# A change to a kernel

A Trainium2 kernel in Tile. Each change is traced through the code before it is run; then its result is given, and at the end why.

## The inputs

From the reference program:

~~~python
D_MODEL = 1024
BATCH = 1
SEQ = 256
DEPTH = 2
GRID_W = 64
CTX_LEN = 256
N_MOD = 9
D_FF = 2816
N_BRANCH = 4
BRANCH_WIDTH = D_MODEL // 2
GLA_HEADS = 4
GLA_DV = BRANCH_WIDTH // GLA_HEADS
GLA_DK = GLA_DV // 2
GLA_RANK = 16
GLA_NORMALIZER = 16.0
GLA_CHUNK = 64
SGU_GROUPS = 4
SGU_GC = BRANCH_WIDTH // SGU_GROUPS
SGU_CHUNK = 128
FNET_GROUPS = 4
FNET_GC = BRANCH_WIDTH // FNET_GROUPS
CONV_TAPS = 3
EPS = 1e-6
IN_SIZES = (GLA_HEADS * GLA_DK, GLA_HEADS * GLA_DK, BRANCH_WIDTH, BRANCH_WIDTH, 2 * GLA_RANK,
            BRANCH_WIDTH, BRANCH_WIDTH, BRANCH_WIDTH, BRANCH_WIDTH, BRANCH_WIDTH, BRANCH_WIDTH)
COL_Q = GLA_HEADS * GLA_DK
COL_K = 2 * GLA_HEADS * GLA_DK
COL_V = COL_K + BRANCH_WIDTH
COL_R = COL_V + BRANCH_WIDTH
COL_A = COL_R + 2 * GLA_RANK
IN_WIDTH = COL_A + 6 * BRANCH_WIDTH
kernel_name = 'hybrid_gla_sgu_fnet_conv_dit_block'
_drawn_inputs = setup_inputs
def setup_inputs(seed: int = 0) -> dict:
    key = jax.random.key(seed)
    ks = jax.random.split(key, 22)
    def nrm(k, shape, scale):
        return scale * jax.random.normal(k, shape, jnp.float32)
    return {
        'x': nrm(ks[0], (BATCH, SEQ, D_MODEL), 1.0),
        'c': nrm(ks[1], (BATCH, D_MODEL), 1.0),
        'ctx': nrm(ks[2], (BATCH, CTX_LEN, D_MODEL), 1.0),
        'c_ctx': nrm(ks[3], (D_MODEL,), 1.0),
        'w_ada': nrm(ks[4], (DEPTH, D_MODEL, N_MOD * D_MODEL), 0.5 * D_MODEL ** -0.5),
        'b_ada': nrm(ks[5], (DEPTH, N_MOD * D_MODEL), 0.02),
        'g_norm': 1.0 + nrm(ks[6], (DEPTH, 3, D_MODEL), 0.05),
        'w_ff1': nrm(ks[7], (DEPTH, 2, D_MODEL, D_FF), D_MODEL ** -0.5),
        'w_ff3': nrm(ks[8], (DEPTH, 2, D_MODEL, D_FF), D_MODEL ** -0.5),
        'w_ff2': nrm(ks[9], (DEPTH, 2, D_FF, D_MODEL), D_FF ** -0.5),
        'w_in': nrm(ks[10], (DEPTH, D_MODEL, IN_WIDTH), D_MODEL ** -0.5),
        'w_gla_a2': nrm(ks[11], (DEPTH, 2, GLA_RANK, GLA_HEADS * GLA_DK), GLA_RANK ** -0.5),
        'b_gla_a2': 2.0 + nrm(ks[12], (DEPTH, 2, GLA_HEADS * GLA_DK), 0.1),
        'g_gla_norm': 1.0 + nrm(ks[13], (DEPTH, GLA_HEADS, GLA_DV), 0.05),
        'w_sgu': nrm(ks[14], (DEPTH, SGU_GROUPS, SGU_CHUNK, SGU_CHUNK), 0.5 * SGU_CHUNK ** -0.5),
        'b_sgu': 1.0 + nrm(ks[15], (DEPTH, SGU_GROUPS, SGU_CHUNK), 0.1),
        'w_conv': nrm(ks[16], (DEPTH, CONV_TAPS, BRANCH_WIDTH), CONV_TAPS ** -0.5),
        'w_branch': nrm(ks[17], (DEPTH, N_BRANCH, BRANCH_WIDTH, D_MODEL), BRANCH_WIDTH ** -0.5),
        'w_gate': nrm(ks[18], (DEPTH, N_BRANCH, D_MODEL, D_MODEL), D_MODEL ** -0.5),
        'b_gate': nrm(ks[19], (DEPTH, N_BRANCH, D_MODEL), 0.02),
        'w_out': nrm(ks[20], (DEPTH, D_MODEL, D_MODEL), D_MODEL ** -0.5),
        'g_final': 1.0 + nrm(ks[21], (D_MODEL,), 0.05),
    }
def setup_inputs(seed=0):
    import zlib
    import numpy as np
    out = dict(_drawn_inputs(seed))
    spreads = {}
    factors = {'b_gla_a2': 53.184, 'g_gla_norm': 7.203, 'b_gate': 8.0, 'w_gla_a2': 8.0, 'b_sgu': 2.702}
    for name, (base, spread) in spreads.items():
        noise = np.random.default_rng([zlib.crc32(name.encode()), seed]).standard_normal(out[name].shape)
        drawn = base * np.exp(spread * noise) if base else spread * noise
        out[name] = jnp.asarray(drawn.astype(out[name].dtype))
    for name, factor in factors.items():
        out[name] = (out[name] * factor).astype(out[name].dtype)
    return out
~~~

## The kernel

This version passes the check below.

~~~python
from contextlib import ExitStack
import concourse.bass as bass
import concourse.tile as tile
from concourse import mybir
from concourse._compat import with_exitstack
F32 = mybir.dt.float32
F32R = mybir.dt.float32r
U8 = mybir.dt.uint8
AF = mybir.ActivationFunctionType
ALU = mybir.AluOpType
D = 1024
KT = 8
FT = 22
PARTS = [(0, 8), (8, 7), (15, 7)]
LAT = (0, 256)
CTX = (256, 256)
BOTH = (0, 512)
EPS = 1e-6
RING = 4
RAW = 3
EVERY = (30 * 512, 36 * 256)
ADA_TAGS = ["gx", "gy", "gf", "gq"]
class _Unit:
    def __init__(self, chunks, fn):
        self.chunks = chunks
        self.fn = fn
class _Program:
    CAP = {"w": RAW, "ada": 2, "ada0": 4}
    def __init__(self, nc, pool):
        self.nc, self.pool = nc, pool
        self.units = []
        self.side = []
        self.nada = 0
        self.wait = False
        self.work, self.every = 0, 0
    def add(self, chunks, fn):
        self.units.append(_Unit(chunks, fn))
    def fetch(self, spec):
        nc, pool = self.nc, self.pool
        kind, src = spec
        n = src.free_size()
        if kind == "w":
            raw = pool.tile([128, 1024], F32, tag="raw", name="raw", bufs=RAW)
        else:
            tag = ADA_TAGS[self.nada % len(ADA_TAGS)]
            self.nada += 1
            raw = pool.tile([128, 1024], F32, tag=tag, name="ada_raw")
        nc.sync.dma_start(out=raw[:, :n], in_=src)
        return raw, n
    def split(self, raw, n):
        nc, pool = self.nc, self.pool
        hi = pool.tile([128, 1024], F32R, tag="whi", name="whi", bufs=RING)
        lo = pool.tile([128, 1024], F32R, tag="wlo", name="wlo", bufs=RING)
        nc.scalar.copy(hi[:, :n], raw[:, :n])
        nc.vector.tensor_tensor(lo[:, :n], raw[:, :n], hi[:, :n].bitcast(F32), ALU.subtract)
        return hi, lo
    def tick(self, force=False):
        if not force and self.work < self.every:
            return
        self.work = 0
        while self.side:
            try:
                next(self.side[0])
                return
            except StopIteration:
                self.side.pop(0)
    def drain(self):
        while self.side:
            self.tick(True)
    def ahead(self, need=-1):
        while True:
            while self.nf < len(self.flat):
                uj, spec = self.flat[self.nf]
                kind = spec[0]
                if uj > need and self.fetched[kind] >= self.CAP[kind]:
                    break
                if kind == "w" and self.fetched[kind] >= RAW:
                    break
                self.fetched[kind] += 1
                self.raws.append(self.fetch(spec))
                self.nf += 1
            if self.ns >= self.nf:
                return
            uj, spec = self.flat[self.ns]
            kind = spec[0]
            if kind == "w":
                if self.held >= (1 if self.wait and uj > need else RING):
                    return
                self.held += 1
                self.fetched["w"] -= 1
                t = self.split(*self.raws[self.ns])
            else:
                t = self.raws[self.ns][0]
            self.raws[self.ns] = None
            self.got.setdefault(uj, []).append(t)
            self.ns += 1
    def release(self):
        self.held -= 1
        self.freed += 1
        self.ahead()
    def run(self):
        self.flat = [(ui, s) for ui, u in enumerate(self.units) for s in u.chunks]
        self.got, self.raws, self.nf, self.ns, self.held = {}, [], 0, 0, 0
        self.fetched = dict.fromkeys(self.CAP, 0)
        for ui, u in enumerate(self.units):
            self.ahead(ui)
            self.freed = 0
            u.fn(*self.got.pop(ui, []))
            for kind, _ in u.chunks[self.freed:]:
                if kind == "w":
                    self.held -= 1
                else:
                    self.fetched[kind] -= 1
@with_exitstack
def kernel_body(ctx: ExitStack, tc: tile.TileContext, I, out: bass.AP):
    nc = tc.nc
    V, S, G, T = nc.vector, nc.scalar, nc.gpsimd, nc.tensor
    cp = ctx.enter_context(tc.tile_pool(name="const", bufs=1))
    pool = ctx.enter_context(tc.tile_pool(name="work", bufs=1))
    ps = ctx.enter_context(tc.tile_pool(name="ps", bufs=1, space=bass.MemoryType.PSUM))
    dr = ctx.enter_context(tc.tile_pool(name="dr", bufs=1, space=bass.MemoryType.DRAM))
    P = _Program(nc, pool)
    def mm_ps(name="mm"):
        return ps.tile([128, 512], F32, tag="mm", name=name, bufs=5)
    def sm_ps(name="sm"):
        return ps.tile([128, 512], F32, tag="sm", name=name, bufs=3)
    def tmp(name="tmp"):
        return pool.tile([128, 512], F32, tag="tmp", name=name, bufs=5)
    def const(name, shape, eng=S):
        t = cp.tile(shape, F32, tag=name, name=name)
        eng.dma_start(out=t, in_=I[name])
        return t
    x = pool.tile([128, KT, 512], F32, tag="x", name="x")
    cvec = const("cvec", [128, KT, 2])
    ident = const("ident", [128, 128])
    gnorm = const("gnorm", [128, 6, KT])
    bada = const("bada", [128, 2, 72])
    ones = cp.tile([128, 128], F32, tag="ones", name="ones")
    V.memset(ones, 1.0)
    mhalf = cp.tile([128, 16], F32, tag="mhalf", name="mhalf")
    V.memset(mhalf, -0.5)
    cond = cp.tile([128, KT, 32], F32, tag="cond", name="cond")
    V.memset(cond, 0.0)
    S.activation(out=cond[:, :, 0:2], in_=cvec, func=AF.Silu)
    for s in range(2):
        S.dma_start(out=x[:, 4 * s:4 * s + 4, :], in_=I["xT"][:, 4 * s:4 * s + 4, :])
    K_ = {}
    def late_consts():
        K_["qscale"] = const("qscale", [128, 1], G)
        K_["bgla"] = const("bgla", [128, 2, 4], G)
        K_["ggla"] = const("ggla", [128, 2, 4], G)
        K_["bgate"] = const("bgate", [128, 2, 4, KT], G)
        K_["wconv"] = const("wconv", [128, 2, 3, 4], G)
        K_["gfin"] = const("gfin", [128, KT], G)
        maskf = pool.tile([128, 7, 128], F32, tag="gk", name="maskf")
        G.dma_start(out=maskf, in_=I["masks"])
        K_["masks"] = cp.tile([128, 7, 128], U8, tag="masks", name="masks")
        G.tensor_copy(K_["masks"], maskf)
        K_["cs128"] = const("cs128", [128, 256], G)
        K_["c256"] = const("c256", [128, 2, 256], G)
        K_["s256"] = const("s256", [128, 2, 256], G)
    mods = [cp.tile([128, 72, 2], F32, tag=f"mods{l}", name=f"mods{l}") for l in range(2)]
    ada = {}
    def finish_mod(l, m, ns):
        dst = mods[l][:, 8 * m:8 * m + 8, 0:ns]
        if m in (1, 4, 7):
            g = gnorm[:, 3 * l + m // 3, :]
            V.scalar_tensor_tensor(dst, dst, 1.0, g.unsqueeze(2).to_broadcast([128, KT, ns]), ALU.add, ALU.mult)
        elif m in (2, 8):
            V.tensor_scalar(dst, dst, 0.5, None, ALU.mult)
    def ada_first(m, kt):
        def fn(raw):
            if kt == 0:
                ada["ps"] = sm_ps("ada")
            acc = ada["ps"]
            for j in range(4):
                T.matmul(acc[32 * j:32 * j + 32, 0:256], lhsT=cond[:, kt, :],
                         rhs=raw[:, 256 * j:256 * j + 256], start=(kt == 0), stop=(kt == KT - 1))
            if kt == KT - 1:
                ev = tmp("ada_ev")[:, 0:256]
                S.copy(ev, acc[:, 0:256])
                tr = sm_ps("ada_t")
                for u in range(2):
                    T.transpose(tr[:, 128 * u:128 * u + 128], ev[:, 128 * u:128 * u + 128], ident)
                V.tensor_tensor(
                    mods[0][:, 8 * m:8 * m + 8, :].rearrange("p (j u) v -> p u j v", u=2),
                    tr[:, 0:256].rearrange("p (u j w) -> p u j w", u=2, j=4)[:, :, :, 0:2],
                    bada[:, 0, 8 * m:8 * m + 8].rearrange("p (j u) -> p u j", u=2).unsqueeze(3)
                    .to_broadcast([128, 2, 4, 2]),
                    ALU.add,
                )
                finish_mod(0, m, 2)
        return [("ada0", I["wada0"][kt * 128:(kt + 1) * 128, m * 1024:(m + 1) * 1024])], fn
    def load_cond():
        cb = pool.tile([128, 4, 1024], F32, tag="m", name="condb")
        nc.sync.dma_start(out=cb[:, 0:2, :], in_=I["condb"])
        ada["c"] = cb
    def silu_cond():
        cb = ada["c"]
        S.activation(out=cb[:, 0:2, :], in_=cb[:, 0:2, :], func=AF.Silu)
        ada["junk"] = pool.tile([128, 1024], F32, tag="ga", name="junk")
    def ada_unit(l, m, d):
        ns = 1 if l == 1 and m > 4 else 2
        def fn(raw):
            for st in range(ns):
                V.scalar_tensor_tensor(ada["junk"], raw, 1.0, ada["c"][:, st, :],
                                       ALU.mult, ALU.mult, accum_out=mods[l][:, 8 * m + d, st:st + 1])
            if d == KT - 1:
                dst = mods[l][:, 8 * m:8 * m + 8, 0:ns]
                V.tensor_tensor(dst, dst, bada[:, l, 8 * m:8 * m + 8].unsqueeze(2).to_broadcast([128, KT, ns]), ALU.add)
                finish_mod(l, m, ns)
        return [("ada", I["wadaT"][9 * l + m - 2, d])], fn
    def mod(l, m, d, st):
        return mods[l][:, 8 * m + d, st:st + 1]
    def w3(w, nk=KT):
        return w.rearrange("p (k c) -> p k c", c=128)
    def passes(acc, c, w, rhs, k0, nk, first, last, mode="all"):
        c0, cw = c
        hi, lo = w3(w[0]), w3(w[1])
        ops = []
        for k in range(nk):
            xh, xl = rhs(k)
            if mode in ("all", "hi"):
                ops.append((hi[:, k0 + k, :], xh))
            if mode in ("all", "lo"):
                ops.append((hi[:, k0 + k, :], xl))
            if mode in ("all", "hi"):
                ops.append((lo[:, k0 + k, :], xh))
        n = len(ops)
        for i, (a, b) in enumerate(ops):
            T.matmul(acc[:, c0:c0 + cw], lhsT=a, rhs=b[:, c0:c0 + cw],
                     start=bool(first and i == 0), stop=bool(last and i == n - 1))
            P.work += cw
            if i % 3 == 2:
                P.tick()
    st8 = {}
    def hsrc(k):
        return st8["hh"][:, k, :], st8["hl"][:, k, :]
    def split(dst_hi, dst_lo, src, c=BOTH):
        a, b = c[0], c[0] + c[1]
        S.copy(dst_hi[:, a:b], src[:, a:b])
        V.tensor_tensor(dst_lo[:, a:b], src[:, a:b], dst_hi[:, a:b].bitcast(F32), ALU.subtract)
    def gtile(name):
        return (pool.tile([128, 512], F32R, tag="ghi", name=name + "h", bufs=8),
                pool.tile([128, 512], F32R, tag="glo", name=name + "l", bufs=8))
    def new_sq():
        st8["sq"] = pool.tile([128, 512], F32, tag="sq", name="sq", bufs=1)
    def add_sq(d, c, eng=G):
        a, b = c[0], c[0] + c[1]
        x, sq = st8["x"], st8["sq"]
        if d == 0:
            S.activation(out=sq[:, a:b], in_=x[:, d, a:b], func=AF.Square)
            return
        t = tmp("sqt")
        S.activation(out=t[:, a:b], in_=x[:, d, a:b], func=AF.Square)
        (eng if d < KT - 1 else V).tensor_tensor(sq[:, a:b], sq[:, a:b], t[:, a:b], ALU.add)
    def new_h():
        st8["hh"] = pool.tile([128, KT, 512], F32R, tag="hh", name="hh", bufs=1)
        st8["hl"] = pool.tile([128, KT, 512], F32R, tag="hl", name="hl", bufs=1)
    class Norm:
        def __init__(self, l, m):
            self.l, self.m = l, m
            self.p, self.t, self.r, self.ready = {}, {}, None, set()
        def ms(self, c):
            c0 = c[0]
            p = self.p[c] = sm_ps("ms")
            for u in range(2):
                T.matmul(p[:, u:u + 1], lhsT=st8["sq"][:, c0 + 128 * u:c0 + 128 * u + 128],
                         rhs=ones[:, 0:1], start=True, stop=True)
            ms = self.r = pool.tile([128, 16], F32, tag="ms", name="ms", bufs=2)
            V.tensor_scalar(ms[:, 0:2], p[:, 0:2], 1.0 / D, EPS, ALU.mult, ALU.add)
            G.tensor_tensor(ms[:, 2:4], ms[:, 0:2], mhalf[:, 0:2], ALU.pow)
        def diag(self):
            ms = self.r
            dg = self.dg = tmp("dg")[:, 0:256].rearrange("p (u i) -> p u i", u=2)
            V.tensor_tensor(dg, ident.unsqueeze(1).to_broadcast([128, 2, 128]),
                            ms[:, 2:4].unsqueeze(2).to_broadcast([128, 2, 128]), ALU.mult)
        def bc(self, c):
            T.matmul(self.p[c][:, 256:512], lhsT=ones, rhs=self.dg.rearrange("p u i -> p (u i)"),
                     start=True, stop=True)
            return self.p[c][:, 256:512]
        def scaled(self, c):
            l, m, st = self.l, self.m, c[0] // 256
            a, b = c[0], c[0] + c[1]
            bc = self.bc(c)
            ts_ = self.t[c] = []
            for d in range(KT):
                if d % 2 == 0:
                    t2 = tmp("hn")
                t = t2[:, 256 * (d % 2):256 * (d % 2) + 256]
                V.scalar_tensor_tensor(t, st8["x"][:, d, a:b], mod(l, m + 1, d, st), bc, ALU.mult, ALU.mult)
                ts_.append(t)
        def high(self, c):
            l, m, st = self.l, self.m, c[0] // 256
            a, b = c[0], c[0] + c[1]
            if c not in self.t:
                self.scaled(c)
            self.ready.add(c)
            for d in range(KT):
                S.activation(out=st8["hh"][:, d, a:b], in_=self.t[c][d], func=AF.Identity,
                             bias=mod(l, m, d, st), scale=1.0)
        def low(self, c):
            l, m, st = self.l, self.m, c[0] // 256
            a, b = c[0], c[0] + c[1]
            for d in range(KT):
                t, hh = self.t[c][d], st8["hh"][:, d, a:b].bitcast(F32)
                if d % 2:
                    S.activation(out=t, in_=t, func=AF.Identity, bias=mod(l, m, d, st), scale=1.0)
                    G.tensor_tensor(st8["hl"][:, d, a:b], t, hh, ALU.subtract)
                else:
                    V.scalar_tensor_tensor(st8["hl"][:, d, a:b], t, mod(l, m, d, st), hh, ALU.add, ALU.subtract)
    def head_group(ws, accs, streams, done):
        N = st8["norm"]
        for c in streams:
            if c == LAT:
                if LAT not in N.ready:
                    if LAT not in N.t:
                        N.ms(LAT)
                        N.diag()
                    N.high(LAT)
                if CTX not in streams:
                    N.low(LAT)
            for i, (w, acc) in enumerate(zip(ws, accs)):
                passes(acc, c, w, hsrc, 0, KT, True, False, "hi")
                if c == LAT and CTX in streams:
                    if i == 0:
                        N.low(LAT)
                    elif i == 1:
                        N.ms(CTX)
                        N.diag()
                    elif i == 2:
                        N.high(CTX)
                        N.low(CTX)
            for i, (w, acc) in enumerate(zip(ws, accs)):
                passes(acc, c, w, hsrc, 0, KT, False, True, "lo")
                done(i, c)
                if c == streams[-1]:
                    P.release()
    def tail_group(ds_, ws, rhs, nk, streams, gate, after, nxt):
        N = st8["norm"] = nxt
        for c in streams:
            for i, (d, w) in enumerate(zip(ds_, ws)):
                p = mm_ps()
                passes(p, c, w, rhs, 0, nk, True, True)
                if c == CTX and i == 0:
                    new_h()
                    N.ms(LAT)
                residual(p, d, c, gate)
                add_sq(d, c)
                after(d, c)
                if c == CTX:
                    if i == 0:
                        N.diag()
                        P.release()
                    elif i == 1:
                        N.high(LAT)
                    else:
                        P.release()
                        P.release()
                elif c == streams[-1]:
                    P.release()
        if CTX not in streams:
            new_h()
    def residual(acc, d, c, gate):
        streams = [LAT, CTX] if c == BOTH else [c]
        x = st8["x"]
        for s in streams:
            a, b = s[0], s[0] + s[1]
            V.scalar_tensor_tensor(x[:, d, a:b], acc[:, a:b], gate(d, s[0] // 256), x[:, d, a:b],
                                   ALU.mult, ALU.add)
    def add_ffn(l, s, m, streams, after, weave, nxt):
        rng = BOTH if len(streams) == 2 else LAT
        a, b = rng[0], rng[0] + rng[1]
        gs = {}
        def gate(d, st):
            return mod(l, m + 2, d, st)
        def glu(f, p1, p3):
            sg = tmp("sg")
            S.activation(out=sg[:, a:b], in_=p1[:, a:b], func=AF.Silu)
            g = tmp("g")
            V.tensor_tensor(g[:, a:b], sg[:, a:b], p3[:, a:b], ALU.mult)
            gs[f] = gtile("g")
            split(*gs[f], g, rng)
        def w(name, f):
            return ("w", I[name][l, s, f])
        def head(*ws):
            accs = [mm_ps() for _ in ws]
            def done(i, c):
                if c == streams[-1] and i % 2:
                    glu(i // 2, accs[i - 1], accs[i])
            head_group(ws, accs, streams, done)
        def up(f):
            def fn(w1, w3_):
                p1, p3 = mm_ps(), mm_ps()
                passes(p1, rng, w1, hsrc, 0, KT, True, True)
                P.release()
                passes(p3, rng, w3_, hsrc, 0, KT, True, True)
                glu(f, p1, p3)
            return fn
        def down(d, f0, nf, last):
            def fn(w2):
                p = mm_ps()
                passes(p, rng, w2, lambda k: gs[f0 + k], 0, nf, True, True)
                residual(p, d, rng, gate)
                if last:
                    add_sq(d, rng)
                    after(d, rng)
            return fn
        def tail(ds_, f0, nf):
            def fn(*ws):
                tail_group(ds_, ws, lambda k: gs[f0 + k], nf, streams, gate, after, nxt)
            return fn
        for pi, (f0, nf) in enumerate(PARTS):
            fs = list(range(f0, f0 + nf))
            if pi == 0:
                P.add([w(n, f) for f in (0, 1) for n in ("w1", "w3")], head)
                if l == 0 and s == 0:
                    P.add([], late_consts)
                if l == 0:
                    P.add([], silu_cond)
                weave("up0")
                fs = fs[2:]
            for f in fs:
                P.add([w("w1", f), w("w3", f)], up(f))
                weave("up" if pi else "up0")
            lastp = pi == len(PARTS) - 1
            def w2c(d):
                return ("w", I["w2"][l, s, d][:, f0 * 128:(f0 + nf) * 128])
            nd = KT - 3 if lastp else KT
            for d in range(nd):
                if lastp and d == 0:
                    P.add([], lambda: new_sq())
                P.add([w2c(d)], down(d, f0, nf, lastp))
                weave("down")
            if lastp:
                P.add([w2c(d) for d in range(nd, KT)], tail(list(range(nd, KT)), f0, nf))
    def gla_stream(l, c, A, want_o):
        c0 = c[0]
        st = c0 // 256
        Wr, Wl, aT, a2, v = A["Wr"], A["Wl"], A["aT"], A["a2"], A["v"]
        X = pool.tile([128, 4, 256], F32, tag="gx", name="X")
        Y = pool.tile([128, 4, 256], F32, tag="gy", name="Y")
        F = pool.tile([128, 4, 256], F32, tag="gf", name="F")
        K = pool.tile([128, 4, 256], F32, tag="gk", name="K")
        tok = slice(c0, c0 + 256)
        lo_, hi_ = slice(0, 64), slice(64, 128)
        for hp in range(2):
            p = sm_ps("lg")
            for u in range(2):
                T.matmul(p[:, 256 * u:256 * u + 256], lhsT=a2[:, 2 * hp + u, :], rhs=aT[:, tok], start=True, stop=True)
            for u in range(2):
                h = 2 * hp + u
                S.activation(out=X[:, h, :], in_=p[:, 256 * u:256 * u + 256], func=AF.Abs,
                             bias=K_["bgla"][:, l, h:h + 1], scale=1.0)
                V.tensor_scalar(Y[:, h, :], p[:, 256 * u:256 * u + 256], K_["bgla"][:, l, h:h + 1], 0.0,
                                ALU.add, ALU.min)
        yield
        S.activation(out=X, in_=X, func=AF.Exp, scale=-1.0)
        yield
        S.activation(out=X, in_=X, func=AF.Ln, bias=1.0)
        V.tensor_tensor(Y, Y, X, ALU.subtract)
        yield
        S.activation(out=F, in_=Y, func=AF.Exp, scale=1.0 / 16.0)
        yield
        V.tensor_copy(X[lo_], F[lo_])
        G.memset(X[hi_], 1.0)
        G.memset(Y[lo_], 1.0)
        V.tensor_copy(Y[hi_], F[hi_])
        if want_o:
            Q = pool.tile([128, 4, 256], F32, tag="gq", name="Q")
            M = pool.tile([128, 2, 4, 128], F32, tag="ga", name="A")
            G.memset(K, 0.0)
            for u in range(2):
                p = sm_ps("dg")
                t = slice(c0 + 128 * u, c0 + 128 * u + 128)
                for h in range(4):
                    T.matmul(p[:, 128 * h:128 * h + 128], lhsT=Wl[:, h, t], rhs=Wr[:, h, t], start=True, stop=True)
                S.copy(M[:, u].rearrange("p h i -> p (h i)"), p)
        yield
        def blk(t, H):
            return t.rearrange("p h (n s i) -> p h n s i", s=2, i=H)
        for lev in range(7):
            H = 1 << lev
            NB = 256 // (2 * H)
            Xb, Yb, Fb = blk(X, H), blk(Y, H), blk(F, H)
            if want_o:
                Wrb, Wlb = blk(Wr[:, :, tok], H), blk(Wl[:, :, tok], H)
                Qb, Kb = blk(Q, H), blk(K, H)
                G.memset(Q, 0.0)
                V.tensor_tensor(Qb[lo_, :, :, 1], Wrb[lo_, :, :, 1], Xb[lo_, :, :, 1], ALU.mult)
                V.tensor_tensor(Qb[hi_, :, :, 0], Wlb[hi_, :, :, 0], Yb[hi_, :, :, 0], ALU.mult)
                G.tensor_tensor(Kb[lo_, :, :, 0], Wlb[lo_, :, :, 0], Yb[lo_, :, :, 0], ALU.mult)
                G.tensor_tensor(Kb[hi_, :, :, 1], Wrb[hi_, :, :, 1], Xb[hi_, :, :, 1], ALU.mult)
            def upd(dst, side, other):
                Fv = F.rearrange("p h (n s i) -> p (h n) s i", s=2, i=H)
                dv = dst.rearrange("p h (n s i) -> p (h n) s i", s=2, i=H)
                V.tensor_tensor(dv[:, :, side], dv[:, :, side],
                                Fv[:, :, other, H - 1:H].to_broadcast([128, 4 * NB, H]), ALU.mult)
            upd(X, 1, 0)
            upd(Y, 0, 1)
            Fv = F.rearrange("p h (n s i) -> p (h n) s i", s=2, i=H)
            V.tensor_tensor(Fv[:, :, 1, H - 1], Fv[:, :, 0, H - 1], Fv[:, :, 1, H - 1], ALU.mult)
            if want_o:
                yield
                for u in range(2):
                    p = sm_ps("lv")
                    t = slice(128 * u, 128 * u + 128)
                    for h in range(4):
                        T.matmul(p[:, 128 * h:128 * h + 128], lhsT=K[:, h, t], rhs=Q[:, h, t], start=True, stop=True)
                    V.copy_predicated(M[:, u], K_["masks"][:, lev, :].unsqueeze(1).to_broadcast([128, 4, 128]),
                                      p.rearrange("p (h i) -> p h i", h=4))
            yield
        if want_o:
            V.tensor_tensor(Q[lo_], Wr[lo_, :, tok], X[lo_], ALU.mult)
            V.tensor_tensor(Q[hi_], Wl[hi_, :, tok], Y[hi_], ALU.mult)
        G.tensor_tensor(K[lo_], Wl[lo_, :, tok], Y[lo_], ALU.mult)
        G.tensor_tensor(K[hi_], Wr[hi_, :, tok], X[hi_], ALU.mult)
        yield
        def tot(u, rows):
            return F[rows, :, 128 * u + 127:128 * u + 128].to_broadcast([64, 4, 128])
        def state(name):
            return pool.tile([128, 4, 128], F32, tag="S", name=name, bufs=3)
        us = []
        Xf, Yf = X.rearrange("p h t -> p (h t)"), Y.rearrange("p h t -> p (h t)")
        for u in range(2):
            p = sm_ps("kt")
            for h in range(4):
                T.transpose(p[:, 128 * h:128 * h + 128], K[:, h, 128 * u:128 * u + 128], ident)
            kn = Xf[:, 512 * u:512 * u + 512]
            S.copy(kn, p)
            us.append(kn)
        yield
        pu = []
        for u in range(2):
            p = sm_ps("u")
            for h in range(4):
                T.matmul(p[:, 128 * h:128 * h + 128], lhsT=us[u][:, 128 * h:128 * h + 128],
                         rhs=v[:, 2 * st + u, 128 * h:128 * h + 128], start=True, stop=True)
            pu.append(p.rearrange("p (h e) -> p h e", h=4))
        if st == 1:
            S0, S1 = state("S0"), state("S1")
            G.memset(S0[lo_], 0.0)
            G.memset(S1[hi_], 0.0)
            V.tensor_copy(S1[lo_], pu[0][lo_])
            V.tensor_copy(S0[hi_], pu[1][hi_])
            tf = Yf[:, 0:512].rearrange("p (h e) -> p h e", h=4)
            V.tensor_tensor(tf[lo_], S1[lo_], tot(1, lo_), ALU.mult)
            V.tensor_tensor(tf[hi_], S0[hi_], tot(0, hi_), ALU.mult)
            fin = state("Sf")
            V.tensor_tensor(fin[lo_], tf[lo_], pu[1][lo_], ALU.add)
            V.tensor_tensor(fin[hi_], tf[hi_], pu[0][hi_], ALU.add)
            A["fin"] = fin
        else:
            fin = A["fin"]
            S0, S1 = state("S0"), state("S1")
            V.tensor_copy(S0[lo_], fin[lo_])
            V.tensor_copy(S1[hi_], fin[hi_])
            tf = Yf[:, 0:512].rearrange("p (h e) -> p h e", h=4)
            V.tensor_tensor(tf[lo_], fin[lo_], tot(0, lo_), ALU.mult)
            V.tensor_tensor(tf[hi_], fin[hi_], tot(1, hi_), ALU.mult)
            V.tensor_tensor(S1[lo_], tf[lo_], pu[0][lo_], ALU.add)
            V.tensor_tensor(S0[hi_], tf[hi_], pu[1][hi_], ALU.add)
        if not want_o:
            return
        yield
        for u, Su in ((0, S0), (1, S1)):
            p = sm_ps("o")
            for h in range(4):
                hs = slice(128 * h, 128 * h + 128)
                T.matmul(p[:, hs], lhsT=M[:, u, h, :], rhs=v[:, 2 * st + u, hs], start=True, stop=False)
                T.matmul(p[:, hs], lhsT=Q[:, h, 128 * u:128 * u + 128], rhs=Su[:, h, :], start=False, stop=True)
            sq = Yf[:, 512 * u:512 * u + 512]
            S.activation(out=sq, in_=p, func=AF.Square)
            ms = pool.tile([128, 16], F32, tag="ms", name="oms", bufs=2)
            V.tensor_reduce(ms[:, 0:4], sq.rearrange("p (h e) -> p h e", h=4), mybir.AxisListType.X, ALU.add)
            V.tensor_scalar(ms[:, 4:8], ms[:, 0:4], 1.0 / 128, EPS, ALU.mult, ALU.add)
            G.tensor_tensor(ms[:, 8:12], ms[:, 4:8], mhalf[:, 0:4], ALU.pow)
            V.tensor_tensor(Wr[:, :, c0 + 128 * u:c0 + 128 * u + 128], p.rearrange("p (h e) -> p h e", h=4),
                            ms[:, 8:12].unsqueeze(2).to_broadcast([128, 4, 128]), ALU.mult)
            yield
    def gla_all(l, A, want_ctx):
        yield from gla_stream(l, CTX, A, want_ctx)
        yield
        yield from gla_stream(l, LAT, A, True)
    def add_mixer(l, both, after, nxt):
        rng = BOTH if both else LAT
        a, b = rng[0], rng[0] + rng[1]
        ntt = rng[1] // 128
        streams = [LAT, CTX]
        A = {}
        br = {}
        def wT(i):
            return ("w", I["winT"][l, i])
        def evac_qk(acc, h, c):
            s = slice(c[0], c[0] + c[1])
            S.activation(out=A["Wr"][:, h, s], in_=acc[:, s], func=AF.Identity, scale=K_["qscale"][:, 0:1])
            V.tensor_copy(A["Wl"][0:64, h, s], acc[64:128, s])
            V.tensor_scalar(A["Wl"][64:128, h, s], acc[0:64, s], 0.125, None, ALU.mult)
        def head(*ws):
            accs = [mm_ps() for _ in ws]
            def done(i, c):
                if c == CTX:
                    if i == 0:
                        W = pool.tile([128, KT, 512], F32, tag="x", name="W")
                        A["Wr"], A["Wl"] = W[:, 0:4, :], W[:, 4:8, :]
                    evac_qk(accs[i], i, BOTH)
            head_group(ws, accs, streams, done)
        P.add([wT(h) for h in range(4)], head)
        def proj_a(w):
            p = mm_ps()
            passes(p, BOTH, w, hsrc, 0, KT, True, True)
            A["aT"] = pool.tile([128, 512], F32, tag="sq", name="aT", bufs=1)
            S.copy(A["aT"], p)
            A["a2"] = a2 = pool.tile([128, 4, 128], F32, tag="a2", name="a2")
            S.dma_start(out=a2, in_=I["a2"][l])
            A["wsgu"] = pool.tile([128, 4, 128], F32, tag="wsgu", name="wsgu")
            S.dma_start(out=A["wsgu"], in_=I["wsgu"][l])
            A["bsgu"] = pool.tile([128, 4, 128], F32, tag="bsgu", name="bsgu")
            S.dma_start(out=A["bsgu"], in_=I["bsgu"][l])
        P.add([wT(4)], proj_a)
        def natural(dst_key, tag, shape, which, ch, nt, done, each=None):
            def fn(wa, wb):
                if ch == 0:
                    A[dst_key] = pool.tile(shape, F32, tag=tag, name=dst_key)
                dst = A[dst_key]
                for tt in range(nt):
                    p = mm_ps()
                    ops = []
                    for k in range(KT):
                        w = wa if k < 4 else wb
                        wh = w[0].rearrange("p (k c) -> p k c", c=256)[:, k % 4, :]
                        wl = w[1].rearrange("p (k c) -> p k c", c=256)[:, k % 4, :]
                        ts_ = slice(128 * tt, 128 * tt + 128)
                        xh, xl = st8["hh"][:, k, ts_], st8["hl"][:, k, ts_]
                        ops += [(xh, wh), (xh, wl), (xl, wh)]
                    for i, (x_, w_) in enumerate(ops):
                        T.matmul(p[:, 0:256], lhsT=x_, rhs=w_, start=(i == 0), stop=(i == len(ops) - 1))
                        P.work += 256
                        if i % 3 == 2:
                            P.tick()
                    S.copy(dst[:, tt, 256 * ch:256 * ch + 256], p[:, 0:256])
                    if each:
                        each(ch, tt)
                done()
            return [("w", I["winN"][l, which, ch, kh]) for kh in range(2)], fn
        def start_gla():
            P.work, P.every = 0, EVERY[l]
            P.side.append(gla_all(l, A, both))
        P.add(*natural("v", "v", [128, 4, 512], 0, 0, 4, lambda: None))
        P.add(*natural("v", "v", [128, 4, 512], 0, 1, 4, start_gla))
        def stats(ch, tt):
            if ch == 0 and tt == 0:
                A["bst"] = pool.tile([128, 16, 6], F32, tag="bst", name="bst")
                A["bag"] = pool.tile([128, 16, 2], F32, tag="bag", name="bag")
            for g in (2 * ch, 2 * ch + 1):
                i = 4 * tt + g
                V.bn_stats(A["bst"][:, i, :], A["z"][:, tt, 128 * g:128 * g + 128])
                V.bn_aggr(A["bag"][:, i, :], A["bst"][:, i, :])
        def spread():
            n = 4 * ntt
            A["rs"] = pool.tile([128, 16], F32, tag="lnr", name="lnr")
            V.tensor_scalar(A["rs"][:, 0:n], A["bag"][:, 0:n, 1], EPS, None, ALU.add)
            G.tensor_tensor(A["rs"][:, 0:n], A["rs"][:, 0:n], mhalf[:, 0:n], ALU.pow)
        def whiten(g):
            for tt in range(ntt):
                i = 4 * tt + g
                zs = A["z"][:, tt, 128 * g:128 * g + 128]
                V.tensor_scalar(zs, zs, A["bag"][:, i, 0:1], A["rs"][:, i:i + 1], ALU.subtract, ALU.mult)
        P.add(*natural("z", "m", [128, 4, 1024], 1, 0, ntt, lambda: None, stats))
        P.add(*natural("z", "m", [128, 4, 1024], 1, 1, ntt, spread, stats))
        def proj_su(g):
            def fn(w):
                p = mm_ps()
                passes(p, rng, w, hsrc, 0, KT, True, True)
                if g < 2:
                    four2(g + 2)
                if g == 0:
                    four1(3)
                q = sm_ps("sgu")
                for tt in range(ntt):
                    T.matmul(q[:, 128 * tt:128 * tt + 128], lhsT=A["z"][:, tt, 128 * g:128 * g + 128],
                             rhs=A["wsgu"][:, g, :], start=True, stop=True)
                t = tmp("sgu")
                V.tensor_tensor(t[:, a:b].rearrange("p (n i) -> p n i", i=128),
                                q[:, a:b].rearrange("p (n i) -> p n i", i=128),
                                A["bsgu"][:, g, :].unsqueeze(1).to_broadcast([128, ntt, 128]), ALU.add)
                V.tensor_tensor(t[:, a:b], t[:, a:b], p[:, a:b], ALU.mult)
                br[1, g] = gtile("b")
                split(*br[1, g], t, rng)
            return fn
        four = {}
        def four1(g):
            pts = []
            for s in range(ntt // 2):
                q = sm_ps("f1")
                for u in range(2):
                    T.matmul(q[:, 256 * u:256 * u + 256],
                             lhsT=four[g][:, 256 * s + 128 * u:256 * s + 128 * u + 128],
                             rhs=K_["cs128"], start=True, stop=True)
                pt = tmp("f1")
                S.copy(pt, q)
                pts.append(pt)
            four[g] = pts
        def four2(g):
            br[2, g] = bh, bl = gtile("b")
            q = sm_ps("f2")
            for s in range(ntt // 2):
                for u in range(2):
                    T.matmul(q[:, 256 * s:256 * s + 256], lhsT=four[g][s][:, 256 * u:256 * u + 128],
                             rhs=K_["c256"][:, u, :], start=(u == 0), stop=False)
                    T.matmul(q[:, 256 * s:256 * s + 256], lhsT=four[g][s][:, 256 * u + 128:256 * u + 256],
                             rhs=K_["s256"][:, u, :], start=False, stop=(u == 1))
            split(bh, bl, q, rng)
        def proj_fn(g):
            def fn(w):
                p = mm_ps()
                passes(p, rng, w, hsrc, 0, KT, True, True)
                f = four[g] = tmp("f")
                S.copy(f[:, a:b], p[:, a:b])
                if g > 1:
                    four2(g - 2)
                if g > 0:
                    four1(g - 1)
                whiten(g)
            return fn
        for g in range(4):
            P.add([wT(13 + g)], proj_fn(g))
        for g in range(4):
            P.add([wT(9 + g)], proj_su(g))
        def proj_conv(t_):
            def fn(wc, wx, wb):
                pc = mm_ps()
                passes(pc, rng, wc, hsrc, 0, KT, True, True)
                cc = tmp("cc")
                S.copy(cc[:, a:b], pc[:, a:b])
                P.release()
                px = mm_ps()
                passes(px, rng, wx, hsrc, 0, KT, True, True)
                P.release()
                z = tmp("z")
                V.tensor_tensor(z[:, a:b], cc[:, a:b], px[:, a:b], ALU.mult)
                y = tmp("y")
                def tap(i):
                    return K_["wconv"][:, l, i, t_:t_ + 1]
                V.tensor_scalar(y[:, a:b], z[:, a:b], tap(1), None, ALU.mult)
                rows = [(z[:, 0:256].rearrange("p (r w) -> p r w", w=64), y[:, 0:256].rearrange("p (r w) -> p r w", w=64), 64)]
                if both:
                    rows.append((z[:, 256:512].unsqueeze(1), y[:, 256:512].unsqueeze(1), 256))
                for zr, yr, n in rows:
                    V.scalar_tensor_tensor(yr[:, :, 1:n], zr[:, :, 0:n - 1], tap(0), yr[:, :, 1:n], ALU.mult, ALU.add)
                    V.scalar_tensor_tensor(yr[:, :, 0:n - 1], zr[:, :, 1:n], tap(2), yr[:, :, 0:n - 1], ALU.mult, ALU.add)
                pb = mm_ps()
                passes(pb, rng, wb, hsrc, 0, KT, True, True)
                V.tensor_tensor(y[:, a:b], y[:, a:b], pb[:, a:b], ALU.mult)
                br[3, t_] = gtile("b")
                split(*br[3, t_], y, rng)
            return fn
        def term(k, dp, first, last):
            def fn(wg0, wg1, wb):
                if first and dp == 0:
                    A["m"] = pool.tile([128, KT, 512], F32, tag="m", name="m")
                m = A["m"]
                sg = []
                for u, wg in ((0, wg0), (1, wg1)):
                    p = mm_ps()
                    passes(p, rng, wg, hsrc, 0, KT, True, True)
                    t = tmp("sig")
                    S.activation(out=t[:, a:b], in_=p[:, a:b], func=AF.Sigmoid,
                                 bias=K_["bgate"][:, l, k, 2 * dp + u:2 * dp + u + 1], scale=1.0)
                    sg.append(t)
                    P.release()
                for u in range(2):
                    d = 2 * dp + u
                    p = mm_ps()
                    passes(p, rng, wb, lambda kk: br[k, kk], 4 * u, 4, True, True)
                    if first:
                        V.tensor_tensor(m[:, d, a:b], sg[u][:, a:b], p[:, a:b], ALU.mult)
                        continue
                    V.tensor_tensor(sg[u][:, a:b], sg[u][:, a:b], p[:, a:b], ALU.mult)
                    if last:
                        V.tensor_tensor(m[:, d, a:b], m[:, d, a:b], sg[u][:, a:b], ALU.add)
                        if d < 4:
                            A["mh", d] = gtile("m")
                        else:
                            if d == 4:
                                A["mhi"] = pool.tile([128, 4, 512], F32R, tag="v", name="mhi")
                                A["mlo0"] = pool.tile([128, 2, 512], F32R, tag="gk", name="mlo0")
                                A["mlo1"] = pool.tile([128, 2, 512], F32R, tag="ga", name="mlo1")
                            A["mh", d] = (A["mhi"][:, d - 4, :], A["mlo0" if d < 6 else "mlo1"][:, d % 2, :])
                        split(*A["mh", d], m[:, d, :], rng)
                    else:
                        G.tensor_tensor(m[:, d, a:b], m[:, d, a:b], sg[u][:, a:b], ALU.add)
            return fn
        def add_terms(k, first=False, last=False):
            for dp in range(4):
                P.add([("w", I["wgate"][l, k, 2 * dp]), ("w", I["wgate"][l, k, 2 * dp + 1]),
                       ("w", I["wbranch"][l, k, dp])], term(k, dp, first, last))
        add_terms(1, first=True)
        for t_ in range(4):
            P.add([wT(21 + t_), wT(25 + t_), wT(17 + t_)], proj_conv(t_))
        add_terms(2)
        def proj_r(h):
            def fn(w):
                if h == 0:
                    P.drain()
                p = mm_ps()
                passes(p, rng, w, hsrc, 0, KT, True, True)
                q = sm_ps("oT")
                for tt in range(ntt):
                    T.transpose(q[:, 128 * tt:128 * tt + 128], A["Wr"][:, h, 128 * tt:128 * tt + 128], ident)
                t = tmp("rs")
                S.activation(out=t[:, a:b], in_=p[:, a:b], func=AF.Sigmoid)
                V.scalar_tensor_tensor(t[:, a:b], p[:, a:b], K_["ggla"][:, l, h:h + 1], t[:, a:b], ALU.mult, ALU.mult)
                V.tensor_tensor(t[:, a:b], t[:, a:b], q[:, a:b], ALU.mult)
                br[0, h] = gtile("b")
                split(*br[0, h], t, rng)
                if h == 3:
                    x = pool.tile([128, KT, 512], F32, tag="x", name="x")
                    st8["x"] = x
                    for d in range(KT):
                        S.dma_start(out=x[:, d, a:b], in_=st8["xd"][:, d, a:b])
            return fn
        add_terms(3)
        for h in range(4):
            P.add([wT(5 + h)], proj_r(h))
        add_terms(0, last=True)
        def gate(d, st):
            return mod(l, 5, d, st)
        def msrc(k):
            return A["mh", k]
        def wout(*ds_):
            def fn(*ws):
                ps_ = [mm_ps() for _ in ds_]
                for k0, nk in ((0, 6), (6, 2)) if len(ds_) > 1 else ((0, KT),):
                    for w, p in zip(ws, ps_):
                        passes(p, rng, w, lambda k: msrc(k0 + k), k0, nk, k0 == 0, k0 + nk == KT)
                for d, p in zip(ds_, ps_):
                    residual(p, d, rng, gate)
                    add_sq(d, rng)
                    after(d, rng)
            return fn
        def wout_tail(ds_):
            def fn(*ws):
                tail_group(ds_, ws, msrc, KT, [LAT, CTX] if both else [LAT], gate, after, nxt)
            return fn
        P.add([], new_sq)
        if l == 0:
            P.add([], load_cond)
        P.add([("w", I["wout"][l, d]) for d in range(2)], wout(0, 1))
        for d in range(2, 5):
            P.add([("w", I["wout"][l, d])], wout(d))
        P.add([("w", I["wout"][l, d]) for d in range(5, 8)], wout_tail([5, 6, 7]))
    st8["x"] = x
    ada_list = [(l, m, d) for l in range(2) for m in range(9) for d in range(KT) if l or m > 1]
    pos = [0]
    quota = [0]
    def weave(kind):
        n = {"up0": 2, "up": 1, "down": 1}[kind]
        for _ in range(n):
            if pos[0] < quota[0]:
                P.add(*ada_unit(*ada_list[pos[0]]))
                pos[0] += 1
    def nothing(*_):
        pass
    def spill(d, c):
        a, b = c[0], c[0] + c[1]
        S.dma_start(out=st8["xd"][:, d, a:b], in_=st8["x"][:, d, a:b])
    def new_spill():
        st8["xd"] = dr.tile([128, KT, 512], F32, tag="xd", name="xd")
    def first():
        P.wait = True
        new_sq()
        for d in range(KT):
            add_sq(d, BOTH, V)
        st8["norm"] = Norm(0, 0)
        new_h()
    def first_norm():
        N = st8["norm"]
        N.ms(LAT)
        N.diag()
        N.scaled(LAT)
    P.add([], first)
    for m in (1, 0):
        for kt in range(KT):
            P.add(*ada_first(m, kt))
        if m:
            P.add([], first_norm)
    def started():
        st8["norm"].high(LAT)
        P.wait = False
        load_cond()
    P.add([], started)
    QUOTA = [[48, 80], [128, 128]]
    for l in range(2):
        both = l == 0
        P.add([], new_spill)
        quota[0] = QUOTA[l][0]
        add_ffn(l, 0, 0, [LAT, CTX], spill, weave, Norm(l, 3))
        assert pos[0] == quota[0], pos
        add_mixer(l, both, nothing, Norm(l, 6))
        quota[0] = QUOTA[l][1]
        add_ffn(l, 1, 6, [LAT, CTX] if both else [LAT], nothing, weave, Norm(1, 0))
        assert pos[0] == quota[0], pos
    def final():
        N = st8["norm"]
        N.ms(LAT)
        N.diag()
        bc = N.bc(LAT)
        x = st8["x"]
        for d in range(KT):
            t = tmp("y")
            V.scalar_tensor_tensor(t[:, 0:256], x[:, d, 0:256], K_["gfin"][:, d:d + 1], bc, ALU.mult, ALU.mult)
            (nc.sync if d % 2 else S).dma_start(out=out[d], in_=t[:, 0:256])
    P.add([], final)
    P.run()
def _layout(inp):
    import numpy as np
    f = {k: np.asarray(v) for k, v in inp.items()}
    C = np.ascontiguousarray
    def ktiles(w):
        K, N = w.shape[-2:]
        lead = w.shape[:-2]
        w = w.reshape(lead + (K // 128, 128, N // 128, 128))
        n = len(lead)
        w = w.transpose(tuple(range(n)) + (n + 2, n + 1, n, n + 3))
        return C(w.reshape(lead + (N // 128, 128, K)))
    def chans(v):
        v = v.reshape(v.shape[:-1] + (-1, 128))
        return C(np.moveaxis(v, -1, 0))
    o = {}
    xT = np.concatenate([f["x"][0].T, f["ctx"][0].T], axis=1)
    o["xT"] = C(xT.reshape(8, 128, 512).transpose(1, 0, 2))
    o["cvec"] = C(np.stack([f["c"][0], f["c_ctx"]], -1).reshape(8, 128, 2).transpose(1, 0, 2))
    o["gnorm"] = C(chans(f["g_norm"]).reshape(128, 6, 8))
    o["bada"] = chans(f["b_ada"])
    o["gfin"] = chans(f["g_final"])
    o["wada0"] = C(f["w_ada"][0, :, 0:2048])
    o["wadaT"] = C(np.concatenate([f["w_ada"][0, :, 2048:], f["w_ada"][1]], axis=1).T.reshape(16, 8, 128, 1024))
    o["condb"] = C(np.broadcast_to(np.stack([f["c"][0], f["c_ctx"]])[None], (128, 2, 1024)))
    o["w1"], o["w3"], o["w2"] = ktiles(f["w_ff1"]), ktiles(f["w_ff3"]), ktiles(f["w_ff2"])
    w = f["w_in"]
    cut = np.cumsum([0, 256, 256, 512, 512, 32, 512, 512, 512, 512, 512, 512])
    q, k, v, r, a, su, sv, fn, cb, cc, cx = [w[:, :, cut[i]:cut[i + 1]] for i in range(11)]
    qk = np.concatenate([q.reshape(2, 1024, 4, 64), k.reshape(2, 1024, 4, 64)], axis=-1).reshape(2, 1024, 512)
    apad = np.concatenate([a, np.zeros((2, 1024, 96), np.float32)], axis=-1)
    o["winT"] = ktiles(np.concatenate([qk, apad, r, su, fn, cb, cc, cx], axis=-1))
    wn = np.stack([v, sv], axis=1).reshape(2, 2, 2, 4, 128, 2, 256)
    o["winN"] = C(wn.transpose(0, 1, 5, 2, 4, 3, 6).reshape(2, 2, 2, 2, 128, 1024))
    a2 = f["w_gla_a2"].reshape(2, 2, 16, 4, 64)
    blk = np.zeros((2, 128, 4, 128), np.float32)
    blk[:, 0:16, :, 0:64] = a2[:, 0]
    blk[:, 16:32, :, 64:128] = a2[:, 1]
    o["a2"] = blk
    b2 = f["b_gla_a2"].reshape(2, 2, 4, 64)
    o["bgla"] = C(b2.transpose(1, 3, 0, 2).reshape(128, 2, 4))
    o["ggla"] = C(f["g_gla_norm"].transpose(2, 0, 1))
    o["wsgu"] = C(f["w_sgu"].transpose(0, 3, 1, 2))
    o["bsgu"] = C(np.broadcast_to(f["b_sgu"][:, None], (2, 128, 4, 128)))
    o["wconv"] = chans(f["w_conv"])
    wb = ktiles(f["w_branch"])
    o["wbranch"] = C(wb.reshape(2, 4, 4, 2, 128, 512).transpose(0, 1, 2, 4, 3, 5).reshape(2, 4, 4, 128, 1024))
    o["wgate"] = ktiles(f["w_gate"])
    o["bgate"] = chans(f["b_gate"])
    o["wout"] = ktiles(f["w_out"])
    o["ident"] = np.eye(128, dtype=np.float32)
    o["qscale"] = C(np.repeat(np.float32([0.125, 1.0]), 64)[:, None])
    i = np.arange(128)
    mk = [((i[:, None] >> (l + 1)) == (i[None] >> (l + 1))) & ((i[:, None] >> l) != (i[None] >> l)) for l in range(7)]
    o["masks"] = C(np.stack(mk, 1).astype(np.float32))
    t = 2 * np.pi * np.outer(i, i) / 128
    nrm = 1 / np.sqrt(32768.0)
    o["cs128"] = C((np.concatenate([np.cos(t), np.sin(t)], 1) * nrm).astype(np.float32))
    j = np.arange(256)
    t = 2 * np.pi * ((np.outer(j, j)) % 256) / 256
    o["c256"] = C(np.cos(t).reshape(2, 128, 256).transpose(1, 0, 2).astype(np.float32))
    o["s256"] = C((-np.sin(t)).reshape(2, 128, 256).transpose(1, 0, 2).astype(np.float32))
    return o
def kernel(**inputs):
    import numpy as _np
    import concourse.bacc as _bacc
    from concourse.bass_utils import run_bass_kernel_spmd as _run
    nc = _bacc.Bacc("TRN2", target_bir_lowering=False, num_devices=1)
    lay = _layout(inputs)
    arrays, I = {}, {}
    for name, a in lay.items():
        a = _np.ascontiguousarray(a)
        arrays[f"in_{name}_dram"] = a
        I[name] = nc.dram_tensor(f"in_{name}_dram", a.shape, mybir.dt.from_np(a.dtype), kind="ExternalInput").ap()
    out = nc.dram_tensor("out_0_dram", (KT, 128, 256), F32, kind="ExternalOutput").ap()
    with tile.TileContext(nc) as tc:
        with tc.manual_schedule():
            kernel_body(tc, I, out)
    r = _run(nc, [arrays], core_ids=[0])
    y = r.results[0]["out_0_dram"]
    return _np.ascontiguousarray(y.reshape(1024, 256).T)[None]
~~~

## The check

Each version is built for the chip and then run in the instruction-level simulator with its race detector on. The run must end, and the outputs must be finite and agree with the reference within bounds. A version can fail by a data race, a semaphore race, a deadlock, NaN or inf, wrong values, a read of memory that it has not written, or a refusal by the build. The simulator fills memory that was never written with NaN and refuses most reads of bytes that still belong to an earlier tile. Tile gives a tile its slot at its first write; tiles of one tag take their slots in the order in which the code first writes them, while other ready work may be reordered; a deadlock over slots is found when the kernel is built. The race detector takes semaphore waits and drains, with what follows from them, as order. Queue order serves between TensorE's matmuls and transposes, except in the row-tile case below; on another engine it does not order a compute instruction's write after an earlier compute instruction's read, whatever the distance. It also counts as data races, when nothing orders them, two engines on one PSUM bank and 32-partition quadrant, reads included; two matmuls from different row tiles of one tiling mode into one bank and quadrant; and two Pool instructions in which different Q7 cores both read or both write the same 16 partitions, the cores being counted from each operand's start partition. A wait on an engine's compute instruction covers its earlier compute instructions. Most reads of SBUF or PSUM bytes last written under another tensor's name are refused, padding included.

## Change 1, to the kernel above

~~~diff
--- before.py
+++ after.py
@@ -323,10 +323,9 @@
             for i, (w, acc) in enumerate(zip(ws, accs)):
                 passes(acc, c, w, hsrc, 0, KT, True, False, "hi")
                 if c == LAT and CTX in streams:
-                    if i == 0:
+                    if i == 1:
+                        N.ms(CTX)
                         N.low(LAT)
-                    elif i == 1:
-                        N.ms(CTX)
                         N.diag()
                     elif i == 2:
                         N.high(CTX)
@@ -418,11 +417,11 @@
                     P.add([], late_consts)
                 if l == 0:
                     P.add([], silu_cond)
-                weave("up0")
+                weave("head")
                 fs = fs[2:]
             for f in fs:
                 P.add([w("w1", f), w("w3", f)], up(f))
-                weave("up" if pi else "up0")
+                weave("up0" if pi == 0 else "up")
             lastp = pi == len(PARTS) - 1
             def w2c(d):
                 return ("w", I["w2"][l, s, d][:, f0 * 128:(f0 + nf) * 128])
@@ -431,7 +430,8 @@
                 if lastp and d == 0:
                     P.add([], lambda: new_sq())
                 P.add([w2c(d)], down(d, f0, nf, lastp))
-                weave("down")
+                if pi == 0:
+                    weave("down")
             if lastp:
                 P.add([w2c(d) for d in range(nd, KT)], tail(list(range(nd, KT)), f0, nf))
     def gla_stream(l, c, A, want_o):
@@ -855,8 +855,7 @@
     pos = [0]
     quota = [0]
     def weave(kind):
-        n = {"up0": 2, "up": 1, "down": 1}[kind]
-        for _ in range(n):
+        for _ in range(WEAVE[quota[0]][kind]):
             if pos[0] < quota[0]:
                 P.add(*ada_unit(*ada_list[pos[0]]))
                 pos[0] += 1
@@ -890,6 +889,8 @@
         P.wait = False
         load_cond()
     P.add([], started)
+    WEAVE = {48: dict(head=2, up0=2, up=2, down=1), 80: dict(head=0, up0=2, up=2, down=0),
+             128: dict(head=1, up0=2, up=2, down=1)}
     QUOTA = [[48, 80], [128, 128]]
     for l in range(2):
         both = l == 0
~~~

### Trace

1. The hunks in order.
 - `head_group`: with both streams, `N.low(LAT)` leaves i=0 and now sits at i=1, between `N.ms(CTX)` and `N.diag()`. It touches `hl`, the `tmp` tiles "hn" and "dg", the `ms` tiles and one `sm` PSUM bank.
 - `add_ffn`, after the head: `weave("up0")` becomes `weave("head")`.
 - Up loop: the kind is the same value written another way, "up0" for part 0 and "up" otherwise.
 - Down loop: `weave("down")` is kept only for part 0.
 - `weave`: the count is now `WEAVE[quota[0]][kind]`.
 - `WEAVE` is a new dict with keys 48, 80 and 128. Through these, the ada units (tags gx, gy, gf, gq, junk in "ga", condb in "m") move in the unit list.

2. Hunk 1, values. Does `N.low(LAT)` still use the right state after `N.ms(CTX)`? `ms` sets `self.p[CTX]` and `self.r`. `low` reads only `self.t[LAT]`, `hh`, `mod(...)` and the LAT columns. `diag` then reads `self.r`, the CTX statistics, as it must. `bc(CTX)` at i=2 reads `self.p[CTX]` and `self.dg`. The state closes.

3. Hunk 1, first use of `hl`. Who reads LAT columns of `hl` first? The "hi" passes build ops from `xh` only; `xl` enters only in mode "lo" or "all". The "lo" loop starts after the whole first loop of four accumulators, so `low(LAT)` at i=1 is traced before it. Both callers with two streams pass four weights (`for f in (0, 1) for n in ("w1", "w3")`, and `wT(h) for h in range(4)`), so i=1 and i=2 exist. The one-stream case takes `if CTX not in streams: N.low(LAT)`, which is untouched.

4. Hunk 1, `tmp` slots, five of them. `scaled(LAT)` holds four "hn" tiles until `low(LAT)`. They now live across i=0 and `ms(CTX)`. Does another `tmp` tile arrive in that gap? `passes` may call `P.tick`, but `P.side` gets a generator only in `start_gla` and is emptied by `P.drain()` in `proj_r(0)`, so it is empty in a head. `ms` uses `sm_ps` and the `ms` tag, no `tmp`. `diag` takes one `tmp` after `low`, when the four "hn" tiles have had their last reads. The next `scaled(CTX)` takes four: one dg plus four is five. In `tail_group`, the third `add_sq` takes the slot of the LAT dg, whose reader `bc(LAT)` is already emitted, or of an earlier `add_sq`, whose reader is emitted too. `new_spill`, between units, takes a DRAM tile only. No shortage.

5. Hunk 1, a cycle between engines? Queue of TensorE: w0 hi, w1 hi, ms(CTX), w2 hi, bc(CTX), w3 hi, then w0 lo. VectorE: the `ms` scalar op after the ms matmuls, the even parts of `low(LAT)`, then diag after GpSimd's pow. ScalarE: the odd biases of `low(LAT)`, then `high(CTX)` after the scaled tiles, which wait for bc(CTX). GpSimd: pow, then the odd subtractions. Every wait points to something emitted earlier, so there is no cycle. In place `S.activation(out=t, in_=t ...)` still follows the `high(LAT)` reads of the same `t`, since `high(LAT)` ran before the head or at its start.

6. Hunk 1, PSUM. Live `sm` tiles are p[LAT], whose last read was in `scaled(LAT)`, and p[CTX]: two of three. The Trainium skill (PSUM page) says two engines on one bank and quadrant collide, and the language serializes that within a tensor. The ms matmuls (columns 0 and 1) and bc (256 to 512) use one bank in TensorE order, each with its own start and no open accumulation elsewhere in that bank. The second ms column's start clears bits only, not data, and nothing accumulates there. Closes.

7. Name of `WEAVE`. `weave` refers to it as a free variable of `kernel_body`, assigned after `P.add([], started)` and before the first `add_ffn`. `quota[0]` takes 48, 80, 128, 128 before each `add_ffn`; all three keys exist and all dicts hold head, up0, up, down. No KeyError.

8. Counts against the asserts. PARTS gives ups of 6 (after the head's two), 7, 7. Part 0 has eight downs.
 - Quota 48, from 0: 2 + 6·2 + 8·1 + 14 + 14 = 50, at least 48.
 - Quota 80, from 48: 0 + 12 + 0 + 14 + 14 = 40, at least 32.
 - Quota 128, from 80: 1 + 12 + 8 + 28 = 49, at least 48.
 - Last call: pos is already 128, zero needed.
 `ada_list` has 7·8 + 9·8 = 128 entries, so no index overrun. Both asserts hold.

9. Is each modulation written before its reader is traced? Order is l=0 m=2..8, then l=1 m=0..8, eight units each.
 - First FFN: m=2 ends at unit 8, by up(4); the gate reads it in part 2 downs. Running totals: 14 after part 0 ups, 22 after its downs, 36 after part 1, 48 by the sixth up of part 2. `Norm(0,3)` is used in the tail, after that. m=5, 6, 7 (units 24 to 47) are also done for the mixer.
 - Second FFN: m=8 is its first eight, done inside part 0's ups. `Norm(1,0)` needs its units 8 to 23; totals are 12, then 26 after part 1, before the tail. It ends with l=1 m=2.
 - Third FFN: m=3, 4 are its first sixteen; 13 after part 0 ups, 21 after downs, before the tail. All 48 are in by the last up.
 - Last FFN gate l=1 m=8 was done in the third FFN.
 No unwritten read.

10. condb and junk. `silu_cond` is added before `weave("head")` in both l=0 FFNs. The third FFN uses the cb and junk left by the second; the mixer of l=1, which takes "m" and "ga" again, starts after all 128 units. With head=0 the junk's first write only comes later, still after mlo1's last read in the wout tail. Closes.

11. `ahead` with the new pattern. Could an ada fetch claim a tag whose older raw still lacks its reader? `CAP["ada"]` is 2, an ada unit has one chunk, and four tags rotate, so the tag's former unit has already run. The delicate start, where ada0 shares those tags, has the same unit order as before: head, two ada, up, two ada, then single ones after downs; the first difference is part 1 of the first FFN. Flat order for parts 1 and 2 is w, w, a, a, the form part 0 already takes.

12. Could a weight unit miss a tile? Held tiles come in flat order and a unit needs at most four, equal to RING, so with earlier units released the current unit's chunks come first. An ada in front adds no held count. A blocked ada beyond `need` only delays later weights, and is passed when its unit runs. In the second FFN ada fetches come later than before; any early reach covers a few weights of wout or the head, long after `P.drain()`, so gx to gq are free of gla tiles. When a mixer starts, every ada unit added before it has been emitted.

13. Weighing. No fault was found in order, slots, counts or values. The riskiest new access is `low(LAT)`, held back while four of five `tmp` slots stay live; it closes on `diag` being emitted after `low`, and on the "lo" loop following the whole "hi" loop. The next is the modulation schedule, closed by the totals in steps 8 and 9. The forecast is a pass.

Verdict before the run: it passes the check (chance of passing: 93 in 100).

### Result

The version passed the check.

## Why change 1 passed

A near version read memory that it had not written, or went out of bounds:

~~~text
RuntimeError: Attempt to read data for sbuf tensor mods0_86 (id: 14) accessed memory that's uninitialized
~~~

From that version to this one:

~~~diff
--- before.py
+++ after.py
@@ -890,5 +890,5 @@
         load_cond()
     P.add([], started)
-    WEAVE = {48: dict(head=2, up0=2, up=2, down=1), 80: dict(head=0, up0=1, up=2, down=0),
+    WEAVE = {48: dict(head=2, up0=2, up=2, down=1), 80: dict(head=0, up0=2, up=2, down=0),
              128: dict(head=1, up0=2, up=2, down=1)}
     QUOTA = [[48, 80], [128, 128]]
~~~

The tightest place is the second feed-forward of layer 0, where `ada_unit` must finish m=8 before its gate is read. `residual` is called on every trip of `down`, not only when `last` holds, so the downs of part 0 already read `mod(l, m + 2, d, st)`, that is `mods[0]` columns 64 to 71. `ada_list` entries 48 to 55 write them, and the unit with `d == KT - 1` adds the bias and halves.

The line that keeps it right is `80: dict(head=0, up0=2, up=2, down=0)`. Part 0 has six `up` units after the head, so 0 + 6·2 = 12 ada units precede the first down, and eight are needed.

The near version differs only in `up0=1`: 0 + 6·1 = 6 units. Columns for d=6 and d=7 are unwritten, `down=0` adds none, and the part 0 downs reach d=6. The message names `mods0`, read uninitialized; it does not name the reader, but in the code only that `residual` reads those columns before they are written. Its assert still holds, 6 + 14 + 14 = 34 against 32. The deciding rule comes from the check, which fails a read of memory that was not written; the order of the units comes from the code.

The moved `N.low(LAT)` is sound: the "hi" passes never read `hl`, and the "lo" loop follows.

On a chip. No chip run of this version is shown, and a pass in the simulator leaves that open.

The trace in hindsight. The forecast was right, and step 9 decides it, with one false reason. It says of m=2 "the gate reads it in part 2 downs". In fact `down` calls `residual` in every part, so part 0 reads the gate first. The totals still hold: m=2 is complete after `up(4)`, 2 + 3·2 = 8, and m=8 after the fourth up, 4·2 = 8, both before the first down.

Step 13 ranks `low(LAT)` as riskiest; the near run points to the m=8 deadline. Step 8's sums recount correctly, but the asserts check totals only, and the near version met them.

Step 4's "takes the slot of the LAT dg" rests on a slot assignment that is not printed. The pass settles the doubts over slots and cycles for the simulator.

To carry over. When side units that produce per-column values are rescheduled, count those emitted before the first reader of each value, including readers in every pass of a split accumulation; an assert on the final total does not check that deadline.
